# A change to a kernel

A Trainium2 kernel in raw Bass. Each change is traced through the code before it is run; then its result is given, and at the end why.

## The inputs

From the reference program:

~~~python
D_MODEL = 1024
BATCH = 1
SEQ = 256
DEPTH = 2
HEAD_DIM = 64
A_HEADS = 8
B_HEADS = 4
C_HEADS = 4
A_WIDTH = A_HEADS * HEAD_DIM
B_WIDTH = B_HEADS * HEAD_DIM
C_WIDTH = C_HEADS * HEAD_DIM
MIX_WIDTH = A_WIDTH + B_WIDTH + C_WIDTH
MOBA_BLOCK = 256
MOBA_TOPK = 3
MOBA_QCHUNK = 128
RET_CHUNK = 256
MLSTM_CHUNK = 128
PAD_MULT = 256
CONV_K = 4
RMS_EPS = 1e-6
HEAD_NORM_EPS = 1e-5
ROPE_BASE = 10000.0
SPLIT_SIZES = [A_WIDTH] * 4 + [B_WIDTH] * 4 + [C_WIDTH] * 5 + [C_HEADS, C_HEADS]
N_IN = sum(SPLIT_SIZES)
DEPTH_2 = 1
GRID_W = 64
D_MIX = D_MODEL
N_Q_HEADS = 8
N_KV_HEADS = 2
GQA_GROUP = N_Q_HEADS // N_KV_HEADS
ATTN_W = N_Q_HEADS * HEAD_DIM
KV_W = N_KV_HEADS * HEAD_DIM
LRU_W = D_MIX - ATTN_W
LRU_BLOCKS = 8
LRU_BW = LRU_W // LRU_BLOCKS
LRU_C = 8.0
CONV_W = 4
CONV_PAD_L = 2
ROPE_THETA = 10000.0
ROPE_HALF = HEAD_DIM // 2
Q_BLOCK = 128
N_EXPERTS = 32
TOP_K = 4
D_FF = D_MODEL
SWIGLU_ALPHA = 1.702
SWIGLU_LIMIT = 7.0
MOE_BLOCK = 256
NORM_EPS = 1e-5
def setup_inputs(seed=0):
    out = dict(first_inputs(seed))
    for name, value in second_inputs(seed + 1).items():
        if name != "x":
            out[name + "_2"] = value
    return out
def setup_inputs(seed=0):
    import zlib
    import numpy as np
    out = dict(_drawn_inputs(seed))
    spreads = {}
    factors = {'b_gate_2': 8.0, 'b_up_2': 24.172, 'b_down_2': 8.0}
    for name, (base, spread) in spreads.items():
        noise = np.random.default_rng([zlib.crc32(name.encode()), seed]).standard_normal(out[name].shape)
        drawn = base * np.exp(spread * noise) if base else spread * noise
        out[name] = __import__('jax').numpy.asarray(drawn.astype(out[name].dtype))
    for name, factor in factors.items():
        out[name] = (out[name] * factor).astype(out[name].dtype)
    return out
~~~

## The kernel

This version passes the check below. Parts that the changes do not touch are left out, as marked.

~~~python
from contextlib import ExitStack
import numpy as np
import concourse.bass as bass
from concourse import mybir
F32 = mybir.dt.float32
BF16 = mybir.dt.bfloat16
I32 = mybir.dt.int32
U32 = mybir.dt.uint32
ALU = mybir.AluOpType
ACT = mybir.ActivationFunctionType
AX = mybir.AxisListType.X
P = 128
D = 1024
S = 256
TC = S // P
KC = D // P
HD = 64
DEPTH = 2
A_HEADS, B_HEADS, C_HEADS = 8, 4, 4
N_IN = 4360
IN2 = 1792
LRU = 512
LC = LRU // P
Q_HEADS, KV_HEADS = 8, 2
E = 32
TOPK = 4
T = 64
SLOTS = 6
SLOT = 4096
CAUSAL = 3 * P
LRU_C, SWIGLU_ALPHA, SWIGLU_LIMIT = 8.0, 1.702, 7.0
RMS_EPS, HEAD_EPS, NORM_EPS = 1e-6, 1e-5, 1e-5
SCALE = HD ** -0.5
IN_GROUPS = [(4096, 264), (3072, 512), (0, 512), (512, 512), (3584, 512),
             (1024, 512), (1536, 512), (2048, 512), (2560, 512)]
LAYER_TURNS = 12
IN2_GROUPS = [(768, 512), (512, 256), (0, 512), (1280, 512)]
BLOCK2_TURNS = 6
EXPERT_LOADS = [("w_gate_2", 0), ("w_up_2", 0), ("w_gate_2", 1), ("w_up_2", 1), ("w_down_2", 0), ("w_down_2", 1)]
EXPERT_TURNS = len(EXPERT_LOADS)
TR_L, PJ_L, SC_L = 16, 18, 27
ARG_L, RES_L, POW_L = 8, 11, 3
OUT_L = 4
PJ_0, OUT_0 = 5, 2
STEPS_L = 105
MAIN_STEPS, PRE_STEPS, EX_STEPS = 6, 1, 8
# ... lines 47 to 50 left out
N_ROWS = DEPTH * N_ROWS1 + 68
N_PARAM_LOADS = 3 * DEPTH + 9 + 6
def shape_constants():
# ... lines 54 to 88 left out
    t["iota64"] = np.tile(np.arange(T, dtype=f), (P, 2))
    t["iota32"] = np.tile(np.arange(E, dtype=f), (P, 1))
# ... lines 91 to 96 left out
def build(nc, ins, out):
    consts_at = ins["consts_at"]
    ctx = ExitStack()
    with ctx:
        def sb(name, shape, dt=F32):
            return ctx.enter_context(nc.sbuf_tensor(name, shape, dt))
        def sem(name):
            return ctx.enter_context(nc.semaphore(name))
        ring = sb("ring", [P, SLOTS + 2, SLOT])
        def before(slot, at, shape):
            n = int(np.prod(shape))
            a = ring[:, SLOTS + slot, at:at + n]
            dims = "abc"[:len(shape)]
            return a.rearrange(f"p ({' '.join(dims)}) -> p {' '.join(dims)}", **dict(zip(dims, shape)))
        const = sb("const", [P, ins["consts"].shape[1]])
        def K(name):
            a, n = consts_at[name]
            return const[:, a:a + n]
# ... lines 115 to 129 left out
        small = sb("small", [P, 256])
# ... lines 131 to 157 left out
        def four(a):
            return a.rearrange("p (c s) -> p c s", c=4)
# ... lines 160 to 177 left out
        def lam(i):
            return small[:, 136 + 8 * i:144 + 8 * i]
# ... lines 180 to 182 left out
        def piece(*shape):
            n = int(np.prod(shape))
            a = mem2[:, at[0]:at[0] + n]
            at[0] += n
            return a if len(shape) == 1 else a.rearrange("p (c n) -> p c n", c=shape[0])
# ... lines 188 to 201 left out
        bank = [ctx.enter_context(nc.psum_tensor(f"bank{i}", [P, 512], F32)) for i in range(8)]
        PJ, TR, SC = bank[0:4], bank[4:6], bank[6:8]
        LB = [bank[6], bank[7], bank[4], bank[5]]
        DB = [bank[0], bank[2], bank[6], bank[7]]
        GB, UB, YB, XS, XTB, HTB, OB = bank[0], bank[1], bank[2], bank[3], bank[4], bank[5], bank[6:8]
        x_in, consts_in = sem("x_in"), sem("consts_in")
        ident_in = sem("ident_in")
        params_in, roww_in = sem("params_in"), sem("roww_in")
        w_in_slot = [sem(f"w_in_slot{i}") for i in range(SLOTS + 2)]
        w_used = sem("w_used")
        load_begun = sem("load_begun")
        x_ready = sem("x_ready")
# ... lines 214 to 216 left out
        pj_ready, pj_used = sem("pj_ready"), sem("pj_used")
        sc_ready, sc_used = sem("sc_ready"), sem("sc_used")
# ... lines 219 to 226 left out
        dve_step = sem("dve_step")
# ... lines 228 to 237 left out
            def __init__(self, eng, s, base=0):
                self.eng, self.s, self.base, self.n = eng, s, base, 0
            def go(self, i):
                i.then_inc(self.s, 1)
                self.n += 1
            def wait(self):
                self.eng.wait_ge(self.s, self.base + self.n)
            def do(self, i):
                self.go(i)
                self.wait()
        param_loads = []
        def param(dst, src):
            param_loads.append((dst, src))
        for l in range(DEPTH):
            r = N_ROWS1 * l
            param(rows[r:r + 8, :], ins["norm_w"][l].rearrange("(c p) -> c p", p=P))
            param(rows[r + 8:r + 24, :], ins["conv_w"][l].rearrange("t (c p) -> (t c) p", p=P))
            param(rows[r + 24:r + 28, :], ins["conv_b"][l].rearrange("(c p) -> c p", p=P))
        for name, key, pat in (("norm1_g_2", "norm1", "(c p) -> c p"), ("conv_w_2", "conv_w", "t (c p) -> (t c) p"),
                               ("conv_b_2", "conv_b", "(c p) -> c p"), ("lru_ba_2", "ba", "d (c p) -> (d c) p"),
                               ("lru_bi_2", "bi", "d (c p) -> (d c) p"), ("lru_lam_2", "lam", "d (c p) -> (d c) p"),
                               ("attn_out_g_2", "attn_g", "(c p) -> c p"), ("lru_out_g_2", "lru_g", "(c p) -> c p"),
                               ("norm2_g_2", "norm2", "(c p) -> c p")):
            src = ins[name][0].rearrange(pat, p=P)
            param(rows[COL2[key]:COL2[key] + src.shape[0], :], src)
        param(hw_all[:, :, 0, :], ins["ret_norm_w"].partition_broadcast(P))
        param(hw_all[:, :, 1, :], ins["mlstm_norm_w"].partition_broadcast(P))
        param(qkw[:, 0, :], ins["q_norm_g_2"][0].partition_broadcast(P))
        param(qkw[:, 1, :], ins["k_norm_g_2"][0].partition_broadcast(P))
        param(brout[:, :], ins["b_router_2"][0].partition_broadcast(P))
        block = ctx.enter_context(nc.Block())
        in_loads = [len([t for t in range(LAYER_TURNS - 1) if t % SLOTS == s]) for s in range(SLOTS)]
        slot_base = [DEPTH * n + 1 for n in in_loads]
        @block.sync
        def _(sp):
            sp.dma_start(const[:, 0:2 * P], ins["consts"][:, 0:2 * P]).then_inc(ident_in, 16)
            sp.dma_start(x[:, :, :], ins["x"][0].rearrange("(c p) d -> p c d", p=P)).then_inc(x_in, 16)
            for dst, src in param_loads[0::2]:
                sp.dma_start(dst, src).then_inc(params_in, 16)
            sp.wait_ge(params_in, 16 * N_PARAM_LOADS)
            def load(slot, dst, src):
                sp.dma_start(dst, src).then_inc(w_in_slot[slot], 16)
            def load_cols(slot, w, c0, n):
                load(slot, ring[:, slot, 0:KC * n].rearrange("p (k n) -> p k n", n=n),
                     w[:, c0:c0 + n].rearrange("(k p) n -> p k n", p=P))
            def slot_free(turn, l):
                if turn >= SLOTS:
                    sp.wait_ge(pj_ready, l * PJ_L + (PJ_0 + 2 * (turn - SLOTS + 1)))
                elif turn in (3, 4):
                    sp.wait_ge(out_ready, l * OUT_L + (OUT_0 - 4 + turn))
                else:
                    sp.wait_ge(pj_ready, l * PJ_L + [1, 3, 5, 0, 0, 1][turn])
                sp.sem_inc(load_begun, 1)
            with sp.Fori(0, DEPTH) as l:
                w_in = ins["w_in"][bass.ds(l, 1)].rearrange("a k n -> (a k) n")
                w_out = ins["w_out"][bass.ds(l, 1)].rearrange("a k n -> (a k) n")
                for turn in range(LAYER_TURNS - 1):
                    slot_free(turn, l)
# ... lines 296 to 305 left out
            def load_expert(e, free, odd):
                for turn, (name, h) in enumerate(EXPERT_LOADS):
                    free(turn)
                    src = ins[name][0, e, 512 * h:512 * h + 512, :]
                    slot = turn + (SLOTS if odd and turn < 2 else 0)
                    load(slot, ring[:, slot, :], src.rearrange("a (p c) n -> p (a c n)", p=P))
            def free_of_block2(turn):
                if turn < 4:
                    sp.wait_ge(pj_ready, PJ_0 + DEPTH * PJ_L + [2, 4, 14, 16][turn])
                else:
                    sp.wait_ge(out_ready, OUT_0 + OUT_L * DEPTH + turn)
            def free_of_layers(turn):
                if turn == 0:
                    sp.wait_ge(x_ready, 2 * DEPTH + 6)
                elif turn == 1:
                    sp.wait_ge(out_ready, OUT_0 + OUT_L * DEPTH + 6)
                else:
                    sp.wait_ge(w_used, turn + 1)
            def expert_free(e, turn):
                if turn < 2:
                    sp.wait_ge(w_used, (e - 2) * EXPERT_TURNS + (turn + 1))
                else:
                    sp.wait_ge(w_used, (e - 1) * EXPERT_TURNS + (turn + 1))
                sp.sem_inc(load_begun, 1)
            load_expert(slice(0, 1), free_of_block2, 0)
            load_expert(slice(1, 2), free_of_layers, 1)
            with sp.Fori(0, E // 2 - 1) as pair:
                for odd in range(2):
                    e = pair * 2 + (2 + odd)
                    load_expert(bass.ds(e, 1), lambda turn: expert_free(e, turn), odd)
            sp.wait_ge(x_ready, 2 * DEPTH + 10)
            sp.dma_start(out[0].rearrange("(c p) d -> p c d", p=P), xn[:, :, :]).then_inc(out_done, 16)
            sp.wait_ge(out_done, 16)
        @block.gpsimd
        def _(pool):
            def load(dst, src, s):
                pool.dma_start(dst, src).then_inc(s, 16)
            load(wr[:, :, :], ins["w_router_2"][0].rearrange("(k p) n -> p k n", p=P), wr_in)
            load(roww[:, :], ins["final_norm_w"].partition_broadcast(P), roww_in)
            pool.memset(vC[:, :, :, HD:HD + 1], 1.0).then_inc(fills, 1)
            minus_half = small[:, 224:256]
            pool.memset(minus_half, -0.5).then_inc(fills, 1)
            def power(n, count):
                pool.wait_ge(pow_arg, count)
                pool.tensor_tensor(small[:, 32:32 + n], small[:, 0:n], minus_half[:, 0:n], ALU.pow).then_inc(pow_res, 1)
            pool.wait_ge(fills, 2)
            power(8, 1)
            pool.wait_ge(w_in_slot[1], 16)
            load(const[:, 2 * P:], ins["consts"][:, 2 * P:], consts_in)
            with pool.Fori(1, DEPTH * POW_L) as i:
                power(8, i + 1)
            base_pow = DEPTH * POW_L
            pow_count = [base_pow]
            def power2(n):
                pow_count[0] += 1
                power(n, pow_count[0])
            pool.wait_ge(sc_ready, DEPTH * SC_L)
            pool.memset(lru_w[:, :, :], 0.0).then_inc(lru_w_zero, 1)
            power2(4)
            pool.wait_ge(x_ready, 2 * DEPTH + 4)
            load(roww[:, :], ins["norm2_g_2"][0].partition_broadcast(P), roww_in)
            power2(20)
            power2(4)
            pool.wait_ge(x_ready, 2 * DEPTH + 6)
            pool.memset(bias[:, :, :], 0.0).then_inc(bias_zero, 1)
            pool.wait_ge(bias_zero, 1)
            load(bias[0:E, 0, :], ins["b_gate_2"][0], bias_in)
            load(bias[0:E, 1, :], ins["b_up_2"][0], bias_in)
            load(bdown[:, :], ins["b_down_2"][0], bdown_in)
            power2(2)
            pool.wait_ge(xn_ready, DEPTH + 2)
            load(roww[:, :], ins["final_g_2"].partition_broadcast(P), roww_in)
            power2(2)
        @block.scalar
        def _(act):
            A = nc.scalar.activation
            for dst, src in param_loads[1::2]:
                act.dma_start(dst, src).then_inc(params_in, 16)
            act.dma_start(gb_all[:, :, :], ins["gate_bias"].rearrange("l (g h) -> h l g", g=2),
                          allow_slow_non_contiguous=True).then_inc(params_in, 16)
            act.wait_ge(x_in, 16)
            act.wait_ge(fills, 2)
            def squares(s, ready, src, unread, at=64):
                for c in range(TC):
                    act.wait_ge(s, ready + (c + 1))
                    i = A(unread[:, c, :], src[:, c, :], ACT.Square, accum_out=small[:, at + c:at + 1 + c])
                i.then_inc(act_res, 1)
            with act.Fori(0, DEPTH) as l:
                def unit(u):
                    act.wait_ge(pj_ready, l * PJ_L + (PJ_0 + u + 1))
                    return PJ[u % 4]
                def used(i):
                    i.then_inc(pj_used, 1)
                def arg(n):
                    act.wait_ge(act_arg, l * ARG_L + n)
                def result(i):
                    i.then_inc(act_res, 1)
                def softmax_exp(pair):
                    arg(5 + pair)
                    for h in (2 * pair, 2 * pair + 1):
                        for j, (a, b) in enumerate(((0, P), (P, CAUSAL))):
                            n = 2 * (h % 4) + j
                            i = A(prob[:, h % 4, a:b], prob[:, h % 4, a:b], ACT.Exp, bias=small[:, 96 + n:97 + n],
                                  accum_out=small[:, 104 + n:105 + n])
                    result(i)
# ... lines 411 to 437 left out
                for c in range(TC):
                    b = unit(8 + c)
                    A(vC[:, c, :, 0:HD], b[:, 0:256].rearrange("p (h d) -> p h d", d=HD), ACT.Copy)
                    used(A(eC[:, c, 0:256], b[:, 256:512], ACT.Tanh, scale=0.5))
                softmax_exp(0)
                for c in range(TC):
                    b = unit(10 + c)
                    used(A(vA[:, c, :], b[:, :], ACT.Copy))
                softmax_exp(1)
                act.wait_ge(qkC_ready, l + 1)
                for c in range(2):
                    b = unit(12 + c)[:, :].rearrange("p (c s) -> p c s", c=2)
                    A(agT[:, 2 * c:2 * c + 2, :], b, ACT.Copy)
                    used(A(eg[:, 2 * c:2 * c + 2, :], b, ACT.Tanh, scale=0.5))
                for c in range(2):
                    b = unit(14 + c)
                    used(A(rawB[:, 2 * c:2 * c + 2, :], b[:, :].rearrange("p (c s) -> p c s", c=2), ACT.Copy))
                softmax_exp(2)
                for c in range(TC):
                    b = unit(16 + c)
                    A(vgB[:, c, :], b[:, :], ACT.Copy)
                    used(A(eB[:, c, :], b[:, 256:512], ACT.Tanh, scale=0.5))
                softmax_exp(3)
            n_arg = [DEPTH * ARG_L]
            def arg2():
                n_arg[0] += 1
                act.wait_ge(act_arg, n_arg[0])
            def unit2(u):
                act.wait_ge(pj_ready, DEPTH * PJ_L + PJ_0 + u + 1)
                return PJ[u % 4]
            def used2(i):
                i.then_inc(pj_used, 1)
            act.wait_ge(lru_w_zero, 1)
            for g, name in enumerate(("lru_wa_2", "lru_wi_2")):
                for d in range(2):
                    for j in range(2):
                        act.dma_start(lru_w[HD * j:HD * (j + 1), 8 * d + 4 * g:8 * d + 4 * g + 4, HD * j:HD * (j + 1)],
                                      ins[name][0, d].rearrange("(c j) i o -> j i c o", j=2)[j]).then_inc(lru_w_in, 16)
            squares(x_ready, 2 * DEPTH, x, mem3[:, :].rearrange("p (c d) -> p c d", c=TC))
            squares(xw_ready, 0, xn, mem1[:, :].rearrange("p (c d) -> p c d", c=TC), 66)
            arg2()
# ... lines 479 to 561 left out
        def _(pe):
            mm = nc.tensor.matmul
            tp = nc.tensor.transpose
            def arrived(slot, n):
                pe.wait_ge(w_in_slot[slot], n * 16)
            def slot_cols(slot, n):
                return ring[:, slot, 0:KC * n].rearrange("p (k n) -> p k n", n=n)
            def project_T(b, w, c, n=2):
                for j in range(n):
                    for k in range(KC):
                        i = mm(b[:, S * j:S * j + S], w[:, k, P * (c + j):P * (c + j + 1)], hT[:, k, :],
                               start=(k == 0), stop=(k == KC - 1))
                return i
            def project(b, w, c, n):
                for k in range(KC):
                    i = mm(b[:, 0:n], hT[:, k, P * c:P * (c + 1)], w[:, k, 0:n], start=(k == 0), stop=(k == KC - 1))
                return i
            def causal_scores(b, stationary, moving, r):
                mm(b[:, 0:S], stationary[r:r + HD, 0:P], moving[r:r + HD, :], start=True, stop=True)
                return mm(b[:, S:CAUSAL], stationary[r:r + HD, P:S], moving[r:r + HD, P:S], start=True, stop=True,
                          skip_group_check=True)
            pe.sem_inc(pj_ready, PJ_0)
            pe.sem_inc(out_ready, OUT_0)
            pe.wait_ge(params_in, 16 * N_PARAM_LOADS)
            pe.wait_ge(ident_in, 16)
            tp(TR[1][:, 0:N_ROWS], rows[0:N_ROWS, :], ident[0:N_ROWS, 0:N_ROWS]).then_inc(tr_ready, 1)
            with pe.Fori(0, DEPTH) as l:
                def pj(u):
                    if u >= 4:
                        pe.wait_ge(pj_used, l * PJ_L + (u - 3))
                    return PJ[u % 4]
                def tr(u):
                    pe.wait_ge(tr_used, l * TR_L + max(u, 1))
                    return TR[u % 2]
                def sc(u):
                    if u >= 2:
                        pe.wait_ge(sc_used, l * SC_L + (u - 1))
                    return SC[u % 2]
                def group(g, kind):
                    slot, n = g % SLOTS, IN_GROUPS[g][1]
                    arrived(slot, l * in_loads[slot] + (g // SLOTS + 1))
                    w = slot_cols(slot, n)
                    for j in range(2):
                        b = pj(2 * g + j)
                        i = project_T(b, w, 2 * j) if kind == "T" else project(b, w, j, n)
                        i.then_inc(pj_ready, 1)
                def a_scores(pair):
                    u = [6, 10, 12, 15][pair]
                    banks = [sc(u), sc(u + 1)]
                    q, k = qkA[:, pair, :], qkA[:, 4 + pair, :]
                    for j in range(2):
                        for b, r in zip(banks, (0, HD)):
                            i = mm(b[:, P * j:CAUSAL if j else P], q[r:r + HD, P * j:P * (j + 1)],
                                   k[r:r + HD, 0:P * (j + 1)], start=True, stop=True, skip_group_check=True)
                            if j:
                                i.then_inc(sc_ready, 1)
                def a_turn(pair):
                    pe.wait_ge(probs_ready, l * 4 + (pair + 1))
                    for h in (2 * pair, 2 * pair + 1):
                        b = tr([6, 8, 10, 13][pair] + h % 2)
                        for j in range(3):
                            i = tp(b[:, P * j:P * (j + 1)], prob[:, h % 4, P * j:P * (j + 1)], ident)
                        i.then_inc(tr_ready, 1)
                def a_out(pair):
                    b = sc([14, 17, 24, 25][pair])
                    pe.wait_ge(tr_used, l * TR_L + [9, 11, 13, 16][pair])
                    for kc in range(2):
                        for j in range(2):
                            h = 2 * pair + j
                            src = probT[:, j, 0:S] if kc == 0 else probT[:, j, S:CAUSAL]
                            i = mm(b[HD * j:HD * (j + 1), P * kc:S], vA[:, kc, HD * h:HD * (h + 1)], src,
                                   start=(kc == 0), stop=(kc == 1), skip_group_check=True)
                    i.then_inc(sc_ready, 1)
# ... lines 635 to 644 left out
                group(1, "T")
                pe.wait_ge(pj_used, l * PJ_L + 2)
                b = tr(4)
                for g in range(2):
# ... lines 649 to 654 left out
                pe.wait_ge(act_res, l * RES_L + 5)
                pe.wait_ge(consts_in, 16)
                turned, b = tr(5), sc(0)
                row_head = K("row_head").rearrange("p (h n) -> p h n", h=C_HEADS)
                for pair in range(2):
# ... lines 660 to 663 left out
                    i.then_inc(sc_ready, 1)
                for g, row in enumerate((7, 1)):
                    for c in range(TC):
                        i = tp(turned[:, 8 * g + 4 * c:8 * g + 4 * c + 4], rw[:, row, P * c:P * (c + 1)],
                               ident[0:C_HEADS, 0:C_HEADS])
                i.then_inc(tr_ready, 1)
                group(4, "tok")
                pe.wait_ge(qkC_ready, l + 1)
                for h in range(C_HEADS):
                    causal_scores(sc(2 + h), qkC[:, 2 + h // 2, :], qkC[:, h // 2, :], HD * (h % 2)).then_inc(sc_ready, 1)
                pe.wait_ge(pj_used, l * PJ_L + 8)
                a_scores(0)
                group(5, "tok")
                pe.wait_ge(pj_used, l * PJ_L + 10)
                pe.wait_ge(sc_used, l * SC_L + 6)
                for c in range(TC):
                    b = sc(8 + c)
                    for h in range(C_HEADS):
                        o = b[:, (HD + 1) * h:(HD + 1) * (h + 1)]
                        lhs = [wC[:, h, 0:P]] if c == 0 else [wC[:, h, P:S], wC[:, h, S:CAUSAL]]
                        for s, w in enumerate(lhs):
                            i = mm(o, w, vC[:, s, h, :], start=(s == 0), stop=(s == len(lhs) - 1),
                                   skip_group_check=True)
                    i.then_inc(sc_ready, 1)
                a_scores(1)
                group(6, "T")
                a_turn(0)
                a_scores(2)
                group(7, "T")
                a_out(0)
                a_turn(1)
                a_scores(3)
                group(8, "tok")
                a_out(1)
                for c in range(2):
                    b = sc(18 + c)
                    for j in range(2):
                        i = mm(b[:, S * j:S * (j + 1)], K("swap"), rawB[:, 2 * c + j, :], start=True, stop=True,
                               skip_group_check=True)
                    i.then_inc(sc_ready, 1)
                a_turn(2)
                pe.wait_ge(yC_ready, l + 1)
                b = tr(12)
                for k in range(2):
                    for c in range(TC):
                        i = tp(b[:, S * k + P * c:S * k + P * (c + 1)], yBC[:, 4 * c + 2 * k:4 * c + 2 * k + 2, :], ident)
                i.then_inc(tr_ready, 1)
                pe.wait_ge(rotB_ready, l + 1)
                for h in range(B_HEADS):
                    causal_scores(sc(20 + h), rotB[:, 2 + h // 2, :], rotB[:, h // 2, :], HD * (h % 2)).then_inc(sc_ready, 1)
                a_out(2)
                a_turn(3)
                a_out(3)
                pe.wait_ge(sc_used, l * SC_L + 24)
                b = sc(26)
                for c in range(TC):
                    for h in range(B_HEADS):
                        o = b[:, 256 * c + HD * h:256 * c + HD * (h + 1)]
                        lhs = [sB[:, h, 0:P]] if c == 0 else [sB[:, h, P:S], sB[:, h, S:CAUSAL]]
                        for s, w in enumerate(lhs):
                            i = mm(o, w, vgB[:, s, HD * h:HD * (h + 1)], start=(s == 0), stop=(s == len(lhs) - 1),
                                   skip_group_check=True)
                i.then_inc(sc_ready, 1)
                pe.wait_ge(pj_used, l * PJ_L + 18)
                arrived(3, l * in_loads[3] + 2)
                arrived(4, l * in_loads[4] + 2)
                w = [slot_cols(3, 512), slot_cols(4, 512)]
                def out_rows(k, lhs, first=False):
                    for c in range(TC):
                        for h in range(2):
                            mm(PJ[2 * c + h][:, :], lhs[:, P * c:P * (c + 1)], w[h][:, k, :], start=first, stop=False)
                pe.wait_ge(tr_used, l * TR_L + 14)
                for k in (6, 7):
                    out_rows(k, yT[:, k - 4, :], first=(k == 6))
                pe.wait_ge(sc_used, l * SC_L + 26)
                for k in range(4):
# ... lines 740 to 754 left out
            def tr2():
                pe.wait_ge(tr_used, tr_n[0] - 1)
                tr_n[0] += 1
                return TR[tr_n[0] % 2]
            def pj2(u):
                if u >= 4:
                    pe.wait_ge(pj_used, DEPTH * PJ_L + u - 3)
                return PJ[u % 4]
            def turn_tokens(s, ready, src):
                pe.wait_ge(s, ready)
                for u in range(4):
                    b = tr2()
                    for k in (2 * u, 2 * u + 1):
                        for c in range(TC):
                            o = S * (k - 2 * u) + P * c
                            i = tp(b[:, o:o + P], src[:, c, P * k:P * (k + 1)], ident)
                    i.then_inc(tr_ready, 1)
                pe.wait_ge(tr_used, tr_n[0])
            def group2(g, kind, u):
                slot, n = g, IN2_GROUPS[g][1]
                arrived(slot, DEPTH * in_loads[slot] + 1)
                w = slot_cols(slot, n)
                for j in range(2):
                    b = pj2(u + j)
                    i = project_T(b, w, 2 * j) if kind == "T" else project(b, w, j, n)
                    i.then_inc(pj_ready, 1)
# ... lines 781 to 801 left out
            def scores2(pair):
                if pair:
                    pe.wait_ge(act_res, DEPTH * RES_L + 8 + pair)
                for c in range(TC):
                    for j in range(2):
                        r = HD * j
                        i = mm(SC[j][:, S * c:S * (c + 1)], qkT[r:r + HD, pair, P * c:P * (c + 1)], qkT[r:r + HD, 4, :],
                               start=True, stop=True, skip_group_check=True)
                        if c:
                            i.then_inc(sc_ready, 1)
            def turn2(pair):
                pe.wait_ge(probs_ready, DEPTH * 4 + pair + 1)
                for j in range(2):
                    b = tr2()
                    for kc in range(2):
                        for c in range(TC):
                            i = tp(b[:, S * kc + P * c:S * kc + P * (c + 1)],
                                   p2[:, 2 * (pair % 2) + j, S * c + P * kc:S * c + P * (kc + 1)], ident)
                    i.then_inc(tr_ready, 1)
            def out2(pair):
                pe.wait_ge(tr_used, tr_n[0])
                b = tr2()
                r = HD * (pair % 2)
                for j in range(2):
                    for kc in range(2):
                        i = mm(b[r:r + HD, S * j:S * (j + 1)], v2[:, kc, HD * j:HD * (j + 1)],
                               pT2[:, j, S * kc:S * (kc + 1)], start=(kc == 0), stop=(kc == 1), skip_group_check=True)
                i.then_inc(tr_ready, 1)
            w = [slot_cols(4, 512), slot_cols(5, 512)]
            def attn_rows(ks, first):
                pe.wait_ge(y2_ready, 1 if first else 2)
                for n, k in enumerate(ks):
                    for c in range(TC):
                        for h in range(2):
                            i = mm(PJ[2 * c + h][:, :], yT[:, k, P * c:P * (c + 1)], w[h][:, k, :],
                                   start=(first and n == 0), stop=(not first and n == 1))
                return i
# ... lines 839 to 848 left out
            arrived(5, DEPTH * in_loads[5] + 1)
            pe.wait_ge(pj_used, DEPTH * PJ_L + 16)
            attn_rows((0, 2), True)
            out2(2)
# ... lines 853 to 870 left out
            def halves(f):
                for n in range(2):
                    i = f(n, slice(T * n, T * (n + 1)))
                return i
            def gather(sel):
                for c in range(TC):
                    i = halves(lambda n, at: mm(XS[at, :], sel[:, c, :], xn[:, c, 512 * n:512 * (n + 1)],
                                                start=(c == 0), stop=(c == TC - 1), skip_group_check=True))
                return i
            def turn4(dst, src):
                for c in range(4):
                    i = tp(dst[:, P * c:P * (c + 1)], src[:, P * c:P * (c + 1)], ident)
                return i
            def product(dst, slot, lhs, h, done, odd):
                w = ring[:, slot + (SLOTS if odd and slot < 2 else 0), :].rearrange("p (c n) -> p c n", c=4)
                for c in range(4):
                    i = halves(lambda n, at: mm(dst[at, :], lhs[:, c, T * h:T * (h + 1)], w[:, c, 512 * n:512 * (n + 1)],
                                                start=(h == 0 and c == 0), stop=(done and h == 1 and c == 3),
                                                skip_group_check=True))
                return i
            def biases():
                for m, dst in enumerate((GB, UB)):
                    i = halves(lambda n, at: mm(dst[at, :], bsel[:, :], bias[:, m, 512 * n:512 * (n + 1)],
                                                start=False, stop=True, skip_group_check=True))
                return i
            def add_up(c, gT, y):
                return halves(lambda n, at: mm(OB[n][:, :], gT[at, P * c:P * (c + 1)], y[at, :], start=True, stop=True))
            def turn_gates(i=None):
                for c in range(TC):
                    i = tp(XS[:, P * c:P * (c + 1)], selg[:, c, :], ident)
                return i
# ... lines 902 to 940 left out
                    def weights(turn):
                        if turn >= 2:
                            arrived(turn, e + (slot_base[turn] + 1))
                        elif odd:
                            arrived(SLOTS + turn, pair + 1)
                        else:
                            arrived(turn, pair + (slot_base[turn] + 1))
# ... lines 948 to 998 left out
                    pe.wait_ge(ex["selg"], e + 1)
                    turn_gates().then_inc(ex["gt"], 1)
            pe.wait_ge(ex["y_out"], E + 1)
            pe.wait_ge(ex["gt_out"], E + 1)
            add_up(0, gT, y_sb).then_inc(ex["o"], 1)
            pe.wait_ge(ex["acc"], 2 * E + 1)
            add_up(1, gT, y_sb).then_inc(ex["o"], 1)
        @block.vector
        def _(v):
            tt, ts, stt = v.tensor_tensor, v.tensor_scalar, v.scalar_tensor_tensor
            def bc(a, n):
                return a.unsqueeze(2).to_broadcast([a.shape[0], a.shape[1], n])
            v.memset(small[:, 0:32], 1.0).then_inc(dve_step, 1)
            v.wait_ge(dve_step, 1)
            v.wait_ge(tr_ready, 1)
            v.tensor_copy(cols_all[:, 0:N_ROWS], TR[1][:, 0:N_ROWS]).then_inc(tr_used, 1)
            v.wait_ge(tr_used, 1)
            v.wait_ge(x_in, 16)
            v.sem_inc(x_ready, 2)
            with v.Fori(0, DEPTH) as l:
                st = Steps(v, dve_step, l * STEPS_L + 1)
                def arg(i):
                    i.then_inc(act_arg, 1)
                def result(n):
                    v.wait_ge(act_res, l * RES_L + n)
                def tr(u):
                    v.wait_ge(tr_ready, l * TR_L + (u + 2))
                    return TR[u % 2]
                def tr_done(i):
                    i.then_inc(tr_used, 1)
                def sc(u):
                    v.wait_ge(sc_ready, l * SC_L + (u + 1))
                    return SC[u % 2]
                def sc_done(i):
                    i.then_inc(sc_used, 1)
                def gated(out, tanh, z):
                    return stt(out=out, in0=tanh, scalar=1.0, in1=z, op0=ALU.add, op1=ALU.mult)
                def head_norm(w, gate, nth, ready):
# ... lines 1037 to 1045 left out
                    st.do(tt(flat, flat, gate, ALU.mult))
                    v.wait_ge(pow_res, l * POW_L + nth)
                    stt(out=yBC, in0=yBC, scalar=0.5, in1=bc(small[:, 32:40], HD), op0=ALU.mult,
                        op1=ALU.mult).then_inc(ready, 1)
# ... lines 1050 to 1054 left out
                ts(small[:, 0:2], small[:, 64:66], 1.0 / D, RMS_EPS, ALU.mult, ALU.add).then_inc(pow_arg, 1)
                v.wait_ge(pow_res, l * POW_L + 1)
                st.go(ts(xn[:, 0, :], x[:, 0, :], small[:, 32:33], None, ALU.mult))
                ts(xn[:, 1, :], x[:, 1, :], small[:, 33:34], None, ALU.mult).then_inc(xn_ready, 1)
# ... lines 1059 to 1070 left out
                arg(ts(rw[:, 4, :], rw[:, 3, :], 1.0, None, ALU.add))
                v.wait_ge(pj_used, l * PJ_L + 4)
                w = lambda j, c: cols[:, COL1["conv_w"] + 4 * j + c:COL1["conv_w"] + 4 * j + c + 1]
                for j in range(4):
# ... lines 1075 to 1120 left out
                tri = K("tri").unsqueeze(1).unsqueeze(1).to_broadcast([P, C_HEADS, 2, P])
                v.wait_ge(consts_in, 16)
                st.do(tt(blocks, blocks, tri, ALU.mult))
                v.wait_ge(pj_used, l * PJ_L + 2)
                st.go(gated(cg[:, :, 0:256], eC[:, :, 256:512], cg[:, :, 0:256]))
                for h in range(C_HEADS):
# ... lines 1127 to 1129 left out
                def a_softmax(pair):
                    neg = small[:, 96 + 4 * (pair % 2):100 + 4 * (pair % 2)]
                    for j in range(2):
                        h = 2 * pair + j
                        b = sc([6, 10, 12, 15][pair] + j)
                        sc_done(stt(out=prob[:, h % 4, :], in0=K("dist"), scalar=-(2.0 ** (-8.0 * (h + 1) / A_HEADS)),
                                    in1=b[:, 0:CAUSAL], op0=ALU.mult, op1=ALU.add))
                        v.wait_ge(sc_used, l * SC_L + ([6, 10, 12, 15][pair] + j + 1))
                        st.go(v.tensor_reduce(neg[:, 2 * j:2 * j + 1], prob[:, h % 4, 0:P], AX, ALU.max))
                        st.go(v.tensor_reduce(neg[:, 2 * j + 1:2 * j + 2], prob[:, h % 4, P:CAUSAL], AX, ALU.max))
                    st.wait()
                    arg(ts(neg, neg, -1.0, None, ALU.mult))
                def a_normalise(pair):
                    result(8 + pair)
                    s = small[:, 104 + 4 * (pair % 2):108 + 4 * (pair % 2)]
                    st.do(v.reciprocal(s, s))
                    for j in range(2):
                        h = (2 * pair + j) % 4
                        st.go(ts(prob[:, h, 0:P], prob[:, h, 0:P], s[:, 2 * j:2 * j + 1], None, ALU.mult))
                        i = ts(prob[:, h, P:CAUSAL], prob[:, h, P:CAUSAL], s[:, 2 * j + 1:2 * j + 2], None, ALU.mult)
                        if j:
                            i.then_inc(probs_ready, 1)
                        else:
                            st.go(i)
                def a_turned(pair):
                    for j in range(2):
                        b = tr([6, 8, 10, 13][pair] + j)
                        tr_done(v.tensor_copy(probT[:, j, :], b[:, 0:CAUSAL]))
                def a_gate(pair):
                    b = sc([14, 17, 24, 25][pair])
                    sc_done(stt(out=agT[:, pair, :], in0=b[:, 0:S], scalar=0.5, in1=agT[:, pair, :], op0=ALU.mult,
                                op1=ALU.mult))
# ... lines 1162 to 1175 left out
                flat = yBC.rearrange("p (c h) d -> p c (h d)", c=TC)
                v.wait_ge(pj_used, l * PJ_L + 10)
                st.do(gated(flat, eC[:, :, 0:256], flat))
                a_softmax(1)
# ... lines 1180 to 1182 left out
                a_softmax(2)
                v.wait_ge(pj_used, l * PJ_L + 14)
                st.do(gated(agT[:, :, :], eg[:, :, :], agT[:, :, :]))
                a_normalise(2)
                a_gate(0)
                a_turned(1)
                a_softmax(3)
                v.wait_ge(pj_used, l * PJ_L + 16)
                table = lambda n: K(n).unsqueeze(1)
                st.go(tt(rotB, rawB, table("ret_cos").to_broadcast([P, 4, S]), ALU.mult))
# ... lines 1193 to 1215 left out
                a_gate(3)
                v.wait_ge(pj_used, l * PJ_L + 18)
                st.go(gated(vgB[:, :, 256:512], eB[:, :, :], vgB[:, :, 256:512]))
                b = sc(26)
# ... lines 1220 to 1222 left out
                b = tr(15)
                tr_done(v.tensor_copy(yT[:, 0:2, :], b[:, :].rearrange("p (c s) -> p c s", c=2)))
                for c in range(TC):
                    for h in range(2):
                        v.wait_ge(out_ready, l * OUT_L + (OUT_0 + 2 * c + h + 1))
                        i = tt(x[:, c, 512 * h:512 * (h + 1)], x[:, c, 512 * h:512 * (h + 1)], PJ[2 * c + h][:, :], ALU.add)
                        if h:
                            i.then_inc(x_ready, 1)
                        else:
                            st.go(i)
                v.wait_ge(x_ready, 2 * l + 4)
                assert st.n == STEPS_L, f"STEPS_L = {st.n}"
            st = Steps(v, dve_step, DEPTH * STEPS_L + 1)
            res = Steps(v, act_res, DEPTH * RES_L)
            n_pow, n_tr = [DEPTH * POW_L], [1 + DEPTH * TR_L]
            def arg2(i):
                i.then_inc(act_arg, 1)
            def result2():
                res.n += 1
                res.wait()
            def powered(i):
                i.then_inc(pow_arg, 1)
                n_pow[0] += 1
                v.wait_ge(pow_res, n_pow[0])
            def tr2():
                n_tr[0] += 1
                v.wait_ge(tr_ready, n_tr[0])
                return TR[n_tr[0] % 2]
            def tr2_done(i):
                i.then_inc(tr_used, 1)
            def rstd(eps):
                powered(ts(small[:, 0:2], small[:, 64:66], 1.0 / D, eps, ALU.mult, ALU.add))
            def turned_tokens(scale):
                for u in range(4):
                    b = tr2()
                    if scale is None:
                        tr2_done(v.tensor_copy(hT[:, 2 * u:2 * u + 2, :], b[:, :].rearrange("p (c s) -> p c s", c=2)))
                    else:
                        st.go(ts(hT[:, 2 * u, :], b[:, 0:S], scale(2 * u), None, ALU.mult))
                        tr2_done(ts(hT[:, 2 * u + 1, :], b[:, S:512], scale(2 * u + 1), None, ALU.mult))
# ... lines 1263 to 1281 left out
            for c in range(TC):
                i = stt(out=x[:, c, :], in0=x[:, c, :], scalar=small[:, 32 + c:33 + c], in1=roww[:, :], op0=ALU.mult,
                        op1=ALU.mult)
                i.then_inc(x_ready, 1)
            st.wait()
            turned_tokens(lambda k: col("norm1", k))
# ... lines 1288 to 1301 left out
            st.do(ts(lam(5), lam(3), -LRU_C / 2, None, ALU.mult))
            v.wait_ge(pj_used, DEPTH * PJ_L + 2)
            for j in range(4):
                for c in range(LC):
# ... lines 1306 to 1314 left out
            for d in range(2):
                v.wait_ge(pj_used, DEPTH * PJ_L + 8 + 4 * d)
                c8 = lam(5)[:, 4 * d:4 * d + 4].unsqueeze(2).to_broadcast([P, LC, S])
                arg2(stt(out=gate[d][0][:, :, :], in0=gate[d][0][:, :, :], scalar=1.0, in1=c8, op0=ALU.add, op1=ALU.mult))
# ... lines 1319 to 1329 left out
            def recurrence(d):
                st.do(stt(out=gate[d][1][:, :, :], in0=gate[d][1][:, :, :], scalar=0.5, in1=gate[d][0][:, :, :],
                          op0=ALU.mult, op1=ALU.mult))
                way = (lambda a: a[:, ::-1]) if d else (lambda a: a)
                for c in range(LC):
                    st.go(v.tensor_tensor_scan(way(gate[d][0][:, c, :]), way(decay2[d][:, c, :]), way(gate[d][1][:, c, :]),
                                               0.0, ALU.mult, ALU.add))
            def weighted(src, key, chunks, first, ready):
                for n, c in enumerate(chunks):
                    i = ts(yT[:, first + c, :], src[:, c, :], col(key, c), None, ALU.mult)
                    i.then_inc(ready, 1) if n == len(chunks) - 1 else st.go(i)
            v.wait_ge(pj_used, DEPTH * PJ_L + 14)
            for c in range(TC):
                f = qk[:, c, :, :]
# ... lines 1344 to 1370 left out
            def maxima2(pair):
                neg = neg2[:, 4 * (pair % 2):4 * (pair % 2) + 4]
                v.wait_ge(sc_ready, DEPTH * SC_L + 2 * pair + 2)
                for j in range(2):
                    st.go(v.tensor_reduce(neg[:, 2 * j:2 * j + 2], SC[j][:, :].rearrange("p (c k) -> p c k", c=2), AX, ALU.max))
                st.wait()
                arg2(ts(neg, neg, -SCALE, None, ALU.mult))
            def normalise2(pair):
                result2()
                s = sum2[:, 4 * (pair % 2):4 * (pair % 2) + 4]
                st.do(v.reciprocal(s, s))
                for j in range(2):
                    a = p2[:, 2 * (pair % 2) + j, :].rearrange("p (c k) -> p c k", c=2)
                    i = tt(a, a, bc(s[:, 2 * j:2 * j + 2], S), ALU.mult)
                    i.then_inc(probs_ready, 1) if j else st.go(i)
            def turned2(pair):
                for j in range(2):
                    b = tr2()
                    tr2_done(v.tensor_copy(pT2[:, j, :], b[:, :]))
            def out2(pair):
                b = tr2()
                r, c = HD * (pair % 2), pair // 2
                tr2_done(v.tensor_copy(ao[r:r + HD, c:c + 3:2, :], b[r:r + HD, :].rearrange("p (j s) -> p j s", j=2)))
# ... lines 1394 to 1407 left out
            out2(1)
            v.wait_ge(pj_used, DEPTH * PJ_L + 16)
            v.wait_ge(tr_used, n_tr[0])
            weighted(ao, "attn_g", (0, 2), 0, y2_ready)
# ... lines 1412 to 1432 left out
            for banks, at, last in ((PJ, 32, False), (LB, 34, True)):
                for n in range(4):
# ... lines 1435 to 1438 left out
                    i = stt(out=part, in0=banks[n][:, :], scalar=small[:, at + c:at + c + 1], in1=part, op0=ALU.mult,
                            op1=ALU.add)
                    i.then_inc(x_ready, 1) if last and h else st.go(i)
                st.wait()
            v.wait_ge(x_ready, 2 * DEPTH + 6)
            iota = K("iota64")
            def select(at0, at1, ready):
                st2.go(ts(sel[:, 0, :], iota[:, 0:T], at0, None, ALU.is_equal))
                ts(sel[:, 1, :], iota[:, 0:T], at1, None, ALU.is_equal).then_inc(ready, 1)
# ... lines 1448 to 1515 left out
            def select_gates(at, e):
                for c in range(TC):
                    i = ts(selg[:, c, :], iota, at[c], half_gates[:, c, bass.ds(e, 1)], ALU.is_equal, ALU.mult)
                    yield i
            def hidden(ready, gc_ready, tanh_ready):
                i = ts(g_sb, GB[:, :], SWIGLU_LIMIT, None, ALU.min)
                gc_ready(i)
                st2.go(ts(u_sb, UB[:, :], SWIGLU_LIMIT, -SWIGLU_LIMIT, ALU.min, ALU.max))
                tanh_ready()
                st2.do(gated(g_sb, tanh_g, g_sb))
                stt(out=h_sb.rearrange("q (c p) -> q p c", c=4), in0=u_sb.rearrange("q (p c) -> q p c", c=4), scalar=1.0,
                    in1=g_sb.rearrange("q (p c) -> q p c", c=4), op0=ALU.add, op1=ALU.mult).then_inc(ready, 1)
            def add_sums(c, ready):
                for n in range(2):
                    i = tt(x[:, c, 512 * n:512 * (n + 1)], x[:, c, 512 * n:512 * (n + 1)], OB[n][:, :], ALU.add)
                    i.then_inc(ready, 1) if n else st2.go(i)
# ... lines 1532 to 1590 left out
            for c in range(TC):
                i = stt(out=xn[:, c, :], in0=x[:, c, :], scalar=small[:, 32 + c:33 + c], in1=roww[:, :], op0=ALU.mult,
                        op1=ALU.mult)
                i.then_inc(x_ready, 1)
_INS = ['x', 'norm_w', 'w_in', 'conv_w', 'conv_b', 'gate_bias', 'ret_norm_w', 'mlstm_norm_w', 'w_out', 'final_norm_w',
        'norm1_g_2', 'w_in_2', 'q_norm_g_2', 'k_norm_g_2', 'conv_w_2', 'conv_b_2', 'lru_wa_2', 'lru_ba_2', 'lru_wi_2',
        'lru_bi_2', 'lru_lam_2', 'attn_out_g_2', 'lru_out_g_2', 'w_out_2', 'norm2_g_2', 'w_router_2', 'b_router_2',
        'w_gate_2', 'b_gate_2', 'w_up_2', 'b_up_2', 'w_down_2', 'b_down_2', 'final_g_2']
def kernel(**inputs):
# ... lines 1600 to 1604 left out
    for name in _INS + ["consts"]:
        a = np.ascontiguousarray(tables if name == "consts" else inputs[name])
        arrays[f"in_{name}_dram"] = a
        args[name] = nc.dram_tensor(f"in_{name}_dram", a.shape, mybir.dt.from_np(a.dtype), kind="ExternalInput").ap()
    args["consts_at"] = where
    out = nc.dram_tensor("out_0_dram", (1, S, D), F32, kind="ExternalOutput").ap()
# ... lines 1611 to 1614 left out
~~~

## The check

Each version is built for the chip and then run in the instruction-level simulator with its race detector on. The run must end, and the outputs must be finite and agree with the reference within bounds. A version can fail by a data race, a semaphore race, a deadlock, NaN or inf, wrong values, a read of memory that it has not written, or a refusal by the build. The simulator fills memory that was never written with NaN and refuses most reads of bytes that still belong to an earlier tile. The race detector takes semaphore waits and drains, with what follows from them, as order. Queue order serves between TensorE's matmuls and transposes, except in the row-tile case below; on another engine it does not order a compute instruction's write after an earlier compute instruction's read, whatever the distance. It also counts as data races, when nothing orders them, two engines on one PSUM bank and 32-partition quadrant, reads included; two matmuls from different row tiles of one tiling mode into one bank and quadrant; and two Pool instructions in which different Q7 cores both read or both write the same 16 partitions, the cores being counted from each operand's start partition. A wait on an engine's compute instruction covers its earlier compute instructions. Most reads of SBUF or PSUM bytes last written under another tensor's name are refused, padding included.

## Change 1, to the kernel above

~~~diff
--- before.py
+++ after.py
@@ -275,6 +275,7 @@
             for dst, src in param_loads[0::2]:
                 sp.dma_start(dst, src).then_inc(params_in, 16)
             sp.wait_ge(params_in, 16 * N_PARAM_LOADS)
+            sp.dma_start(const[:, 2 * P:], ins["consts"][:, 2 * P:]).then_inc(consts_in, 16)
             def load(slot, dst, src):
                 sp.dma_start(dst, src).then_inc(w_in_slot[slot], 16)
             def load_cols(slot, w, c0, n):
@@ -349,11 +350,9 @@
                 pool.wait_ge(pow_arg, count)
                 pool.tensor_tensor(small[:, 32:32 + n], small[:, 0:n], minus_half[:, 0:n], ALU.pow).then_inc(pow_res, 1)
             pool.wait_ge(fills, 2)
-            power(8, 1)
-            pool.wait_ge(w_in_slot[1], 16)
-            load(const[:, 2 * P:], ins["consts"][:, 2 * P:], consts_in)
-            with pool.Fori(1, DEPTH * POW_L) as i:
-                power(8, i + 1)
+            with pool.Fori(0, DEPTH) as l:
+                for i, n in enumerate((2, 8, 8)):
+                    power(n, l * POW_L + (i + 1))
             base_pow = DEPTH * POW_L
             pow_count = [base_pow]
             def power2(n):
@@ -449,15 +448,15 @@
                     b = unit(12 + c)[:, :].rearrange("p (c s) -> p c s", c=2)
                     A(agT[:, 2 * c:2 * c + 2, :], b, ACT.Copy)
                     used(A(eg[:, 2 * c:2 * c + 2, :], b, ACT.Tanh, scale=0.5))
+                softmax_exp(2)
                 for c in range(2):
                     b = unit(14 + c)
                     used(A(rawB[:, 2 * c:2 * c + 2, :], b[:, :].rearrange("p (c s) -> p c s", c=2), ACT.Copy))
-                softmax_exp(2)
+                softmax_exp(3)
                 for c in range(TC):
                     b = unit(16 + c)
                     A(vgB[:, c, :], b[:, :], ACT.Copy)
                     used(A(eB[:, c, :], b[:, 256:512], ACT.Tanh, scale=0.5))
-                softmax_exp(3)
             n_arg = [DEPTH * ARG_L]
             def arg2():
                 n_arg[0] += 1
@@ -597,11 +596,11 @@
                     if u >= 2:
                         pe.wait_ge(sc_used, l * SC_L + (u - 1))
                     return SC[u % 2]
-                def group(g, kind):
+                def group(g, kind, parts=(0, 1)):
                     slot, n = g % SLOTS, IN_GROUPS[g][1]
                     arrived(slot, l * in_loads[slot] + (g // SLOTS + 1))
                     w = slot_cols(slot, n)
-                    for j in range(2):
+                    for j in parts:
                         b = pj(2 * g + j)
                         i = project_T(b, w, 2 * j) if kind == "T" else project(b, w, j, n)
                         i.then_inc(pj_ready, 1)
@@ -685,8 +684,9 @@
                             i = mm(o, w, vC[:, s, h, :], start=(s == 0), stop=(s == len(lhs) - 1),
                                    skip_group_check=True)
                     i.then_inc(sc_ready, 1)
+                group(6, "T", (0,))
                 a_scores(1)
-                group(6, "T")
+                group(6, "T", (1,))
                 a_turn(0)
                 a_scores(2)
                 group(7, "T")
@@ -695,6 +695,7 @@
                 a_scores(3)
                 group(8, "tok")
                 a_out(1)
+                pe.wait_ge(pj_used, l * PJ_L + 16)
                 for c in range(2):
                     b = sc(18 + c)
                     for j in range(2):
@@ -1008,15 +1009,13 @@
             tt, ts, stt = v.tensor_tensor, v.tensor_scalar, v.scalar_tensor_tensor
             def bc(a, n):
                 return a.unsqueeze(2).to_broadcast([a.shape[0], a.shape[1], n])
-            v.memset(small[:, 0:32], 1.0).then_inc(dve_step, 1)
-            v.wait_ge(dve_step, 1)
             v.wait_ge(tr_ready, 1)
             v.tensor_copy(cols_all[:, 0:N_ROWS], TR[1][:, 0:N_ROWS]).then_inc(tr_used, 1)
             v.wait_ge(tr_used, 1)
             v.wait_ge(x_in, 16)
             v.sem_inc(x_ready, 2)
             with v.Fori(0, DEPTH) as l:
-                st = Steps(v, dve_step, l * STEPS_L + 1)
+                st = Steps(v, dve_step, l * STEPS_L)
                 def arg(i):
                     i.then_inc(act_arg, 1)
                 def result(n):
@@ -1232,7 +1231,7 @@
                             st.go(i)
                 v.wait_ge(x_ready, 2 * l + 4)
                 assert st.n == STEPS_L, f"STEPS_L = {st.n}"
-            st = Steps(v, dve_step, DEPTH * STEPS_L + 1)
+            st = Steps(v, dve_step, DEPTH * STEPS_L)
             res = Steps(v, act_res, DEPTH * RES_L)
             n_pow, n_tr = [DEPTH * POW_L], [1 + DEPTH * TR_L]
             def arg2(i):
~~~

### Trace

1. The hunks, in order.
   - sync: a new DMA into `const[:, 2 * P:]`, incrementing `consts_in` by 16.
   - gpsimd: the old constant load and its `w_in_slot[1]` wait go. The powers become a `Fori(0, DEPTH)` over widths 2, 8, 8 on `small`, `pow_arg`, `pow_res`.
   - scalar: `softmax_exp(2)` moves before units 14 and 15, and `softmax_exp(3)` before units 16 and 17 (`rawB`, `vgB`, `eB`, `prob`, `act_res`, `pj_used`).
   - tensor: `group` gains `parts`; the first half of group 6 moves before `a_scores(1)`; a wait for `pj_used` 16 is added before the swap matmuls.
   - vector: the memset of `small[:, 0:32]` goes, and the base of `dve_step` drops by 1 in two places.

2. Constant load. Does every reader still wait? PE has `pe.wait_ge(consts_in, 16)` before `K("row_head")`, and `K("swap")` comes later on PE. The Vector engine has `v.wait_ge(consts_in, 16)` just before `tri` is used, and `dist` comes after it in `a_softmax`. One DMA still adds 16. Its columns are disjoint from the identity load `const[:, 0:2 * P]`. The SP wait in front of it, `params_in`, is fed by SP's own loads and ACT's loads, which wait for nothing on SP. This closes.

3. Powers. Layer 0 counts are 1, 2, 3 and layer 1 counts are 4, 5, 6; the old loop gave 1, then 2 to 6, so the totals agree with `base_pow = 6`. Could a power read unwritten `small` once the memset is gone? The first power of a layer now reads columns 0:2, written by `ts(small[:, 0:2], small[:, 64:66], ...)`, which increments `pow_arg`. The width-8 powers serve `head_norm`, which uses `small[:, 32:40]`; its writer of 0:8 is partly left out. The later widths 4, 20, 4 have their argument writers left out too. The old memset is explained by the old first power, which read eight columns when only two were written. Nothing printed reads a column that is unwritten. `minus_half` is covered by `pool.wait_ge(fills, 2)`.

4. `dve_step`. The memset's increment is gone and both printed bases lose 1: layer 0 starts at 0, layer 1 at 105, the second block at 210. No `st` call is added or removed in the layer, so `STEPS_L` stays 105. The construction of `st2` is left out; nothing is concluded from it.

5. Group 6 split. Part 0 is `pj(12)`, waiting for `pj_used` 9; PE has already waited for 10. `a_scores(1)` then takes sc 10 and 11 (waits 9 and 10). Part 1 is `pj(13)`, waiting for 10. The `pj_ready` order stays 12, 13, 14. The banks are PJ[0] and PJ[1], whose earlier units 8 and 9 are drained by that count. This closes.

6. Deadlock through the ACT reorder? `softmax_exp(2)` needs `act_arg` 7, so `a_softmax(2)`, so `a_scores(2)`, which needs `sc_used` up to 12 (`a_softmax(1)`) and, ahead of it, `a_turn(0)` with `probs_ready` 1. None of these needs units 14 or 15. `softmax_exp(3)` needs `a_scores(3)`, behind group 7 (`pj_used` 11, 12), `a_out(0)` (`sc_used` 13), `a_turn(1)` and `sc_used` 15 from `a_gate(0)`. Group 8 needs `pj_used` 13 and 14, which are units 12 and 13, drained before `softmax_exp(2)`. The new wait for 16 needs units 14 and 15, which sit behind `softmax_exp(2)` only. No cycle appears. The `act_res` order stays 8, 9, 10, 11 for the four pairs.

7. `rawB`. Formerly the swap matmuls followed units 14 and 15 through a chain: sc(17) waits for `sc_used` 16, set by `a_softmax(3)`, after `a_normalise(2)` waited for the result of `softmax_exp(2)`, which followed `rawB`. That chain no longer covers `rawB`. The added `pe.wait_ge(pj_used, l * PJ_L + 16)` replaces it, and the Vector engine has `v.wait_ge(pj_used, l * PJ_L + 16)` before `rotB`. Closed by those two lines.

8. `vgB`, the same question for the other moved softmax. ACT writes `A(vgB[:, c, :], b[:, :], ACT.Copy)` in units 16 and 17, completing at `pj_used` 17 and 18. PE reads `vgB[:, s, HD * h:HD * (h + 1)]` as the moving operand into `sc(26)`. PE's `pe.wait_ge(pj_used, l * PJ_L + 18)` stands after those matmuls, ahead of the output projection. What orders the read in the old code? `a_turn(3)` waits for `probs_ready` 4, set by `a_normalise(3)` after `result(11)`, which is `softmax_exp(3)`; that stood behind units 16 and 17 on ACT, so the wait covered them.

9. After the change `softmax_exp(3)` comes ahead of units 16 and 17, so `act_res` 11 says nothing of them. PE's other waits in layer 0 before the read: `pj_used` 16; `yC_ready` 1; `rotB_ready` 1; `probs_ready` 3 and 4; `tr_used` up to 16; `sc_used` 24; and for sc(26), `sc_used` 25. The last is met by the reader of sc(24), `a_gate(2)`. On the Vector engine `v.wait_ge(pj_used, l * PJ_L + 18)` is printed after `a_gate(3)`, whose increment is `sc_used` 26, so 25 comes before that wait. The rotation needs only 16, and `tr_used` 16 needs only the transposes of `prob`.

10. Could a hidden line close it? Vector lines 1193 to 1215 are left out. The printed wait for 18 just before the first Vector use of `vgB` stands as the first such wait that can be seen. Is some ACT completion after unit 17 carried elsewhere? `softmax_exp(3)` was the last ACT result in the layer, and ACT's next work belongs to layer 1 or the second block. Nothing printed gives that order.

11. Consequence in layer 0. ACT runs unit 17 (a Copy into `vgB[:, 1, :]`, then a Tanh) after `softmax_exp(3)`, while PE proceeds through the normalise, transpose and `a_out(3)` steps. By time the copies may well land first, but no semaphore says so. The Trainium skill's architecture overview states that engines run in parallel and synchronise only through semaphores, so the ACT write and the PE read of `vgB` columns 0:256 are unordered. The gate half 256:512 and `eB` are safe behind the Vector wait for 18.

12. Weighing. The constant load, the group split and the `rawB` read are closed by the lines printed; for the powers and the step bases nothing printed speaks against them, but some of their lines are left out. The moved `softmax_exp(3)` takes away the only printed order between the units 16 and 17 copies into `vgB` and the sc(26) matmuls, while its twin for `rawB` received a new wait. Since the detector judges by order and not by elapsed time, a data race on `vgB` in the first layer is the forecast. Wrong values are the lesser possibility, as the copies are likely early in time.

Verdict before the run: it fails with a data race (chance of passing: 8 in 100).

### Result

The version failed with a data race.

~~~text
RaceCondition: Single-core race (core 0)
READ(ring) without proper synchronization with prior op WRITE(ring) which is Activation instruction #58, but this READ is only synchronized with Activation instructions through #57.
Prior Instruction I-530 : ACT Activation wait:S[pj_ready]>=R[Activation_tmp_527] out=[dt.float32@ring_set+26624:[[32768, 128], [1, 512]]] in=[dt.float32@bank0_set:[[512, 128], [1, 512]], 0, 1, 0] func=ActivationFunctionType.Copy 
Current Instruction I-1319 :  PE Matmult wait:S[sc_used]>=R[PE_tmp_1316] out=[dt.float32@bank6_set:[[512, 128], [1, 64]]] in=[dt.float32@ring_set+26624:[[32768, 128], [1, 64]], dt.float32@mem4_set:[[1536, 128], [1, 128]]] start_tensor_calc=True stop_tensor_calc=True tile_size=(128, 128) tile_position=(0, 0) 
~~~

## Trying a fix

Steps 8 and 9 found this. ACT I-530, Activation #58, is unit 16's Copy from bank0 into `vgB` at ring+26624; PE I-1319 is the `sc(26)` matmul into bank6, ordered only through #57, the end of `softmax_exp(3)`. The `pj_used` 18 wait must precede those matmuls.

~~~diff
--- before.py
+++ after.py
@@ -717,4 +717,5 @@
                 a_out(3)
                 pe.wait_ge(sc_used, l * SC_L + 24)
+                pe.wait_ge(pj_used, l * PJ_L + 18)
                 b = sc(26)
                 for c in range(TC):
@@ -726,5 +727,4 @@
                                    skip_group_check=True)
                 i.then_inc(sc_ready, 1)
-                pe.wait_ge(pj_used, l * PJ_L + 18)
                 arrived(3, l * in_loads[3] + 2)
                 arrived(4, l * in_loads[4] + 2)
~~~

Count 18 follows unit 17 in both layers, so both `vgB` copies come before the `sc(26)` reads, and the output projection keeps its wait by queue order. Units 16 and 17 need only group 8 and `softmax_exp(3)`, both served before this point, so no cycle arises. The `rawB` reads already have their own wait. The remaining risk is a second fault in left-out lines, such as the base of `st2`, that the race hid. Chance of passing: 89 in 100.

The patched version passed the check.

The pass confirms the cause and that the race hid no second fault that the check can see; the patched version was not run on a chip. The patch cures the fault and keeps the change's order of work on ACT. It orders slightly more than the reads need: the `c == 0` matmuls read only chunk 0 of `vgB`, yet now also wait for unit 17 and its Tanh. No other printed place needs mending, and the separate hunks are not proven alone.

## Why change 1 failed

The rule is the check's: a semaphore wait orders two engines, and a wait on a compute instruction covers that engine's earlier compute instructions but none behind it. The Trainium skill's architecture overview agrees that engines synchronise only through semaphores and that unsynchronised access is a real hazard. Before the change `softmax_exp(3)` stood behind both `vgB` copies, so the `probs_ready` wait in `a_turn(3)` covered them. A chip could read stale `vgB`; the failing version was not run on one, so no wrong output has been seen there.

The trace in hindsight. Steps 8 and 9 decided it, and they hold: `act_res` 11 no longer speaks for units 16 and 17, and `sc_used` 25 comes from `a_gate(2)`. Recounted: `sc(26)` waits for 26 - 1 = 25, and `a_gate(3)` gives 26. Steps 8 and 10 rested partly on left-out vector lines, namely the call of `a_normalise(3)` and whether a wait for 18 hides among them; the message settles that nothing hidden orders the copy. Step 7's close on `rawB` holds, since the patched version keeps the wait for 16 and passes. Steps 3 and 4, on unseen `small` writers and `st2`, are supported by that pass for the simulator only.

To carry over. When an instruction whose completion others wait on is moved earlier in its engine's queue, list the reads and writes it used to follow and check that each conflicting access on another engine is still ordered after them, by a wait of its own or by a chain of waits. Here the reads of `rawB` received a wait and those of `vgB` did not.
